# A change to a kernel

A Trainium2 kernel in Tile. Each change is traced through the code before it is run; then its result is given, and at the end why.

## The inputs

From the reference program:

~~~python
D_MODEL = 1024
BATCH = 1
SEQ = 1024
DEPTH = 1
MIX_WIDTH = D_MODEL
DIFF_WIDTH = MIX_WIDTH // 2
RET_WIDTH = MIX_WIDTH - DIFF_WIDTH
N_DIFF_HEADS = 4
DIFF_V_DIM = DIFF_WIDTH // N_DIFF_HEADS
DIFF_QK_DIM = DIFF_V_DIM // 2
N_RET_HEADS = 4
RET_V_DIM = RET_WIDTH // N_RET_HEADS
RET_QK_DIM = RET_V_DIM // 2
DIFF_QK_COLS = N_DIFF_HEADS * 2 * DIFF_QK_DIM
RET_QK_COLS = N_RET_HEADS * RET_QK_DIM
SPLIT_SIZES = (DIFF_QK_COLS, DIFF_QK_COLS, DIFF_WIDTH, RET_QK_COLS, RET_QK_COLS, RET_WIDTH, RET_WIDTH)
SPLIT_POINTS = (512, 1024, 1536, 1792, 2048, 2560)
IN_COLS = 3072
ROPE_THETA = 500000.0
ROPE_FRACTION = 4
RET_THETA = 10000.0
Q_BLOCK = 128
RET_CHUNK = 128
N_KEYS = 128
N_EXPERTS = N_KEYS * N_KEYS
PEER_HEADS = 8
PEER_TOPK = 16
PEER_KEY_DIM = 256
PEER_TOKEN_BLOCK = 128
EPS = 1e-6
kernel_name = 'hybrid_diffattn_retnet_peer_encoder'
_drawn_inputs = setup_inputs
def setup_inputs(seed: int = 0) -> dict:
    key = jax.random.key(seed)
    ks = jax.random.split(key, 16)
    f32 = jnp.float32
    nrm = jax.random.normal
    x = nrm(ks[0], (BATCH, SEQ, D_MODEL), f32)
    attn_norm_g = 1.0 + 0.02 * nrm(ks[1], (DEPTH, D_MODEL), f32)
    w_in = nrm(ks[2], (DEPTH, D_MODEL, IN_COLS), f32) * D_MODEL ** -0.5
    diff_lambda = 0.1 * nrm(ks[3], (DEPTH, 4, DIFF_QK_DIM), f32)
    diff_norm_g = 1.0 + 0.02 * nrm(ks[4], (DEPTH, DIFF_V_DIM), f32)
    gammas = 1.0 - jnp.exp2(-5.0 - jnp.arange(N_RET_HEADS, dtype=f32))
    base = jnp.log(-jnp.log(gammas))
    ret_log_decay = base[None, None, :] + 0.05 * nrm(ks[5], (DEPTH, 2, N_RET_HEADS), f32)
    ret_norm_g = 1.0 + 0.02 * nrm(ks[6], (DEPTH, N_RET_HEADS, RET_V_DIM), f32)
    w_out = nrm(ks[7], (DEPTH, MIX_WIDTH, D_MODEL), f32) * MIX_WIDTH ** -0.5
    ffn_norm_g = 1.0 + 0.02 * nrm(ks[8], (DEPTH, D_MODEL), f32)
    peer_w_query = nrm(ks[9], (DEPTH, D_MODEL, PEER_HEADS * PEER_KEY_DIM), f32) * D_MODEL ** -0.5
    peer_sub_keys = nrm(ks[10], (DEPTH, PEER_HEADS, 2, N_KEYS, PEER_KEY_DIM // 2), f32) * (PEER_KEY_DIM // 2) ** -0.5
    peer_u = nrm(ks[11], (DEPTH, N_EXPERTS, D_MODEL), f32) * D_MODEL ** -0.5
    peer_v = nrm(ks[12], (DEPTH, N_EXPERTS, D_MODEL), f32) * PEER_HEADS ** -0.5
    final_norm_g = 1.0 + 0.02 * nrm(ks[13], (D_MODEL,), f32)
    return {'x': x, 'attn_norm_g': attn_norm_g, 'w_in': w_in, 'diff_lambda': diff_lambda,
            'diff_norm_g': diff_norm_g, 'ret_log_decay': ret_log_decay, 'ret_norm_g': ret_norm_g,
            'w_out': w_out, 'ffn_norm_g': ffn_norm_g, 'peer_w_query': peer_w_query,
            'peer_sub_keys': peer_sub_keys, 'peer_u': peer_u, 'peer_v': peer_v,
            'final_norm_g': final_norm_g}
def setup_inputs(seed=0):
    import zlib
    import numpy as np
    out = dict(_drawn_inputs(seed))
    spreads = {}
    factors = {'diff_lambda': 5.582,
     'diff_norm_g': 10.19,
     'ret_norm_g': 11.058,
     'ffn_norm_g': 7.558,
     'final_norm_g': 20.765}
    for name, (base, spread) in spreads.items():
        noise = np.random.default_rng([zlib.crc32(name.encode()), seed]).standard_normal(out[name].shape)
        drawn = base * np.exp(spread * noise) if base else spread * noise
        out[name] = __import__('jax').numpy.asarray(drawn.astype(out[name].dtype))
    for name, factor in factors.items():
        out[name] = (out[name] * factor).astype(out[name].dtype)
    return out
~~~

## The kernel

This version passes the check below. Parts that the changes do not touch are left out, as marked.

~~~python
import math
from contextlib import ExitStack
import numpy as np
import concourse.bass as bass
import concourse.tile as tile
from concourse import mybir
from concourse.masks import make_identity
F32 = mybir.dt.float32
F32R = mybir.dt.float32r
I32 = mybir.dt.int32
BF16 = mybir.dt.bfloat16
U32 = mybir.dt.uint32
AF = mybir.ActivationFunctionType
ALU = mybir.AluOpType
AX = mybir.AxisListType
PSUM = bass.MemoryType.PSUM
DRAM = bass.MemoryType.DRAM
P = 128
D = 1024
T = 1024
NT = T // P
DC = D // P
EPS = 1e-6
LAMBDA_INIT = 0.8 - 0.6 * math.exp(-0.3 * 0)
HP = 16
TOPK = 16
NCAND = 80
NG = 3
SETS = {"A": list(range(NG)), "B": list(range(NG, NT))}
GB = 4
RATE = 2.0 * NG + 1
PO_BUFS = 2
GROUPS = (("rqk", 1536), ("rv", 2048), ("rg", 2560), ("dq", 0), ("dk", 512), ("dv", 1024))
def peer_layer(tc, ap, dbg=None):
    nc = tc.nc
    V, S, G, PE = nc.vector, nc.scalar, nc.gpsimd, nc.tensor
    dbg = dbg or {}
    def bc(a, shape):
        return a.to_broadcast(shape)
    def split(hi, lo, src, scale=None):
        if scale is None:
            S.activation(hi, src, AF.Copy)
            V.tensor_tensor(lo, src, hi.bitcast(F32), op=ALU.subtract)
        else:
            S.activation(hi, src, AF.Copy, scale=scale)
            V.scalar_tensor_tensor(lo, src, scale, hi.bitcast(F32), op0=ALU.mult, op1=ALU.subtract)
    def mm3(out, ah, al, bh, bl, first, last):
        PE.matmul(out, ah, bh, start=first, stop=False)
        PE.matmul(out, ah, bl, start=False, stop=False)
        PE.matmul(out, al, bh, start=False, stop=last)
    with ExitStack() as top:
        const = top.enter_context(tc.tile_pool(name="const", bufs=1))
        dram = top.enter_context(tc.tile_pool(name="dram", bufs=1, space=DRAM))
        ident = const.tile([P, P], F32, name="ident")
        make_identity(nc, ident)
        mhalf = const.tile([P, 8], F32, name="mhalf")
        V.memset(mhalf, -0.5)
        def rsqrt(out, ssq, n, tmp):
            V.tensor_scalar(tmp, ssq, 1.0 / n, EPS, op0=ALU.mult, op1=ALU.add)
            G.tensor_tensor(out, tmp, mhalf[:, : out.shape[1]], op=ALU.pow)
        qk_dr = {n_: dram.tile([4, 2, P, T], F32, name=n_ + "_dr") for n_ in ("dq", "dk")}
        v_dr = dram.tile([T, 2, 512], F32, name="v_dr")
        x1_dr = [dram.tile([P, D], F32, name=f"x1_dr{t}") for t in range(NT)]
        xn_dr = [dram.tile([P, D], F32, name=f"xn_dr{t}") for t in range(NT)]
        mixp = ExitStack()
        mx = mixp.enter_context(tc.tile_pool(name="mx", bufs=1))
        mixr = mx.tile([P, NT, 512], F32, name="mixr")
        with ExitStack() as es:
            rps = ExitStack()
            rp = rps.enter_context(tc.tile_pool(name="rp", bufs=1, side="right"))
            pa = es.enter_context(tc.tile_pool(name="pa", bufs=1))
            pw = es.enter_context(tc.tile_pool(name="pw", bufs=2))
            ps = es.enter_context(tc.tile_pool(name="pm", bufs=1, space=PSUM))
            attn_g = pa.tile([P, DC], F32, name="attn_g")
            S.dma_start(attn_g, ap["attn_g"])
            rqk = [rp.tile([P, 512], F32, name=f"rqk{t}") for t in range(NT)]
            rv = [rp.tile([P, 512], F32, name=f"rv{t}") for t in range(NT)]
            rsx = pa.tile([P, NT], F32, name="rsx")
            rsx8 = pa.tile([P, NT], F32, name="rsx8")
            tmx = pa.tile([P, NT], F32, name="tmx")
            tabs = {}
            def consts():
                for n_, w in (("cos_r", 64), ("sin_r", 64), ("cos_d", 16), ("sin_d", 16)):
                    tabs[n_] = pa.tile([P, NT, w], F32, name=n_)
                    S.dma_start(tabs[n_], ap[n_])
                lg = rp.tile([P, 8], F32, name="lg")
                S.dma_start(lg, bc(ap["ret_ld"], [P, 8]))
                dist = rp.tile([P, 2, P], F32, name="dist")
                S.dma_start(dist, ap["dist"])
                ramp = rp.tile([P, 4], F32, name="ramp")
                S.dma_start(ramp, ap["ramp"])
                ret_g = rp.tile([P, 512], F32, name="ret_g")
                S.dma_start(ret_g, bc(ap["ret_g"], [P, 512]))
                S.activation(lg, lg, AF.Exp)
                V.tensor_scalar_mul(lg, lg, -1.0)
                decT = rp.tile([P, 4, P], F32, name="decT")
                for h in range(4):
                    tb = pw.tile([P, P], F32, name="tb", bufs=1)
                    V.tensor_scalar(tb, dist[:, 1], lg[:, 4 + h:5 + h], None, op0=ALU.mult)
                    V.scalar_tensor_tensor(tb, dist[:, 0], lg[:, h:h + 1], tb, op0=ALU.mult, op1=ALU.add)
                    S.activation(decT[:, h], tb, AF.Exp)
                qkd = rp.tile([P, 4, 4], F32, name="qkd")
                for k in range(4):
                    o = 4 * (k % 2)
                    V.tensor_scalar(qkd[:, k], lg[:, o:o + 4], ramp[:, k:k + 1], None, op0=ALU.mult)
                S.activation(qkd, qkd, AF.Exp)
                cdec = rp.tile([P, 8], F32, name="cdec")
                S.activation(cdec, lg, AF.Exp, scale=float(P))
                tabs.update(ret_g=ret_g, decT=decT, qkd=qkd, cdec=cdec)
            ones = pa.tile([P, 1], F32, name="ones")
            V.memset(ones, 1.0)
            def stats(half, p):
                s = slice(4 * half, 4 * half + 4)
                V.tensor_scalar(tmx[:, s], p[:, 0, 0:4], 1.0 / D, EPS, op0=ALU.mult, op1=ALU.add)
                G.tensor_tensor(rsx[:, s], tmx[:, s], mhalf[:, 0:4], op=ALU.pow)
                V.tensor_scalar_mul(rsx8[:, s], rsx[:, s], 0.125)
            def rope(t, x, n, half, nm):
                cos, sin = tabs["cos_" + nm], tabs["sin_" + nm]
                g = x.rearrange("p (g d) -> p g d", d=64)
                w = 2 * half
                t1 = pw.tile([P, n, w], F32, name="t1" + nm)
                t2 = pw.tile([P, n, w], F32, name="t2" + nm)
                V.tensor_tensor(t1, g[:, :, 0:w], bc(cos[:, t, None, :], [P, n, w]), op=ALU.mult)
                G.tensor_tensor(t2[:, :, 0:half], g[:, :, half:w],
                                bc(sin[:, t, None, 0:half], [P, n, half]), op=ALU.mult)
                G.tensor_tensor(t2[:, :, half:w], g[:, :, 0:half],
                                bc(sin[:, t, None, half:w], [P, n, half]), op=ALU.mult)
                V.tensor_tensor(g[:, :, 0:w], t1, t2, op=ALU.add)
            def evac(nm, t, o):
                r = rsx[:, t:t + 1]
                if nm == "rqk":
                    S.activation(rqk[t][:, 0:256], o[:, 0:256], AF.Copy, scale=r)
                    S.activation(rqk[t][:, 256:512], o[:, 256:512], AF.Copy, scale=rsx8[:, t:t + 1])
                    rope(t, rqk[t], 8, 32, "r")
                elif nm == "rv":
                    S.activation(rv[t], o, AF.Copy, scale=r)
                elif nm == "rg":
                    S.activation(mixr[:, t], o, AF.Silu, scale=r)
                elif nm == "dv":
                    vs = pw.tile([P, 2, 512], F32R, name="vs")
                    split(vs[:, 0], vs[:, 1], o, r)
                    nc.sync.dma_start(v_dr[t * P:(t + 1) * P], vs.bitcast(F32))
                else:
                    qn = pw.tile([P, 512], F32, name="qn")
                    S.activation(qn, o, AF.Copy, scale=rsx8[:, t:t + 1] if nm == "dq" else r)
                    rope(t, qn, 8, 8, "d")
                    return qn
                return None
            def heads(nm, t, qn):
                p = ps.tile([P, 4, P], F32, name="tp")
                for h in range(4):
                    PE.transpose(p[:, h, :], qn[:, h * P:(h + 1) * P], ident)
                qs = pw.tile([P, 4, 2, P], F32R, name="qs")
                split(qs[:, :, 0], qs[:, :, 1], p)
                nc.sync.dma_start(qk_dr[nm].rearrange("h s p t -> p (h s) t")[:, :, t * P:(t + 1) * P],
                                  qs.rearrange("p h s t -> p (h s) t").bitcast(F32))
            st = [rp.tile([P, 4, P], F32, name=f"st{c}") for c in range(NT)]
            def retention():
                qkd, cdec, decT, ret_g = (tabs[n_] for n_ in ("qkd", "cdec", "decT", "ret_g"))
                V.memset(st[0][0:64], 0.0)
                V.memset(st[NT - 1][64:128], 0.0)
                for c in range(NT):
                    kd = pw.tile([P, 4, 2, 64], F32, name="kd")
                    k4 = rqk[c][:, 256:512].rearrange("p (h d) -> p h d", d=64)
                    for k in range(2):
                        G.tensor_tensor(kd[:, :, k, :], k4, bc(qkd[:, 2 + k, :, None], [P, 4, 64]), op=ALU.mult)
                    yield
                    u = ps.tile([P, 4, P], F32, name="ro")
                    for h in range(4):
                        PE.matmul(u[:, h, :], kd[:, h].rearrange("p s d -> p (s d)"),
                                  rv[c][:, h * P:(h + 1) * P], start=True, stop=True)
                    if c + 1 < NT:
                        S.activation(st[c + 1][0:64], u[0:64], AF.Copy)
                    if c:
                        S.activation(st[c - 1][64:128], u[64:128], AF.Copy)
                for i in range(1, NT - 1):
                    for lo, a, b, o in ((0, i, i + 1, 0), (64, NT - 1 - i, NT - 2 - i, 4)):
                        s = slice(lo, lo + 64)
                        for h in range(4):
                            V.scalar_tensor_tensor(st[b][s, h], st[a][s, h], cdec[s, o + h:o + h + 1], st[b][s, h],
# ... lines 181 to 183 left out
                for c in range(NT):
                    qd = pw.tile([P, 4, 2, 64], F32, name="qd", bufs=1)
                    q4 = rqk[c][:, 0:256].rearrange("p (h d) -> p h d", d=64)
                    for k in range(2):
                        G.tensor_tensor(qd[:, :, k, :], q4, bc(qkd[:, k, :, None], [P, 4, 64]), op=ALU.mult)
                    p = ps.tile([P, 4, P], F32, name="tp")
                    for k in range(4):
                        PE.transpose(p[:, k, :], rqk[c][:, k * P:(k + 1) * P], ident)
                    qT = pw.tile([P, 2, 2, P], F32, name="rqT", bufs=1)
                    S.activation(qT.rearrange("p a b t -> p (a b) t"), p, AF.Copy)
                    yield
                    pi = ps.tile([P, 2, 4, P], F32, name="pin")
                    for h in range(4):
                        s = slice(64 * (h % 2), 64 * (h % 2) + 64)
                        PE.matmul(pi[:, h % 2, h // 2, :], qT[s, 1, h // 2, :], qT[s, 0, h // 2, :],
                                  start=True, stop=True)
                    it = pw.tile([P, 4, P], F32, name="it", bufs=1)
                    V.tensor_tensor(it.rearrange("p (a b) t -> p b a t", b=2), pi[:, :, 0:2, :],
                                    decT.rearrange("p (a b) t -> p b a t", b=2), op=ALU.mult)
                    p = ps.tile([P, 4, P], F32, name="tp")
                    for h in range(4):
                        PE.transpose(p[:, h, :], qd[:, h].rearrange("p s d -> p (s d)"), ident)
                    qdT = pw.tile([P, 4, P], F32, name="qdT", bufs=1)
                    S.activation(qdT, p, AF.Copy)
                    yield
                    po = ps.tile([P, 4, P], F32, name="ro")
                    for h in range(4):
                        PE.matmul(po[:, h, :], it[:, h], rv[c][:, h * P:(h + 1) * P], start=True, stop=False)
                        PE.matmul(po[:, h, :], qdT[:, h], st[c][:, h], start=False, stop=True)
                    mu = pw.tile([P, 4], F32, name="mu")
                    V.reduce_sum(mu, po, axis=AX.X)
                    V.tensor_scalar_mul(mu, mu, 1.0 / P)
                    ce = pw.tile([P, 4, P], F32, name="ce")
                    V.tensor_tensor(ce, po, bc(mu[:, :, None], [P, 4, P]), op=ALU.subtract)
                    sq = pw.tile([P, 4, P], F32, name="sq", bufs=1)
                    S.activation(sq, ce, AF.Square)
                    sv = pw.tile([P, 4], F32, name="sv")
                    V.reduce_sum(sv, sq, axis=AX.X)
                    rs = pw.tile([P, 4], F32, name="rs")
                    tm = pw.tile([P, 4], F32, name="tm")
# ... lines 224 to 230 left out
            def load_x(half, squares):
                xs["h"], xs["l"] = [], []
                for c in range(DC):
                    xr = pw.tile([P, 512], F32, name="xr")
                    nc.sync.dma_start(xr, ap["xT"][c * P:(c + 1) * P, half * 512:half * 512 + 512])
                    xh = pa.tile([P, 512], F32R, name=f"xh{c}", tag=f"xh{c}")
                    xl = pa.tile([P, 512], F32R, name=f"xl{c}", tag=f"xl{c}")
                    split(xh, xl, xr, attn_g[:, c:c + 1])
                    if squares is not None:
                        sq = pw.tile([P, 512], F32, name="xsq")
                        G.tensor_tensor(sq, xr, xr, op=ALU.mult)
                        for t in range(4):
                            PE.matmul(squares[:, 0, t:t + 1], sq[:, t * P:t * P + P], ones,
                                      start=c == 0 and t == 0, stop=c == DC - 1 and t == 3)
                    xs["h"].append(xh)
                    xs["l"].append(xl)
                    yield
            order = [(1, "rqk"), (1, "rv"), (0, "rqk"), (0, "rv"), (0, "rg"), (0, "dq"), (0, "dk"), (0, "dv"),
                     (1, "rg"), (1, "dq"), (1, "dk"), (1, "dv")]
            steps, limit = 0, 26
            gidx = {n_: i for i, (n_, _) in enumerate(GROUPS)}
            ret = retention()
            credit, at_half, late = 0.0, None, []
            for gi, (half, nm) in enumerate(order):
                squares = ps.tile([P, 4, P], F32, name="ro") if gi in (0, 2) else None
                xg = iter(()) if half == at_half else load_x(half, squares)
                at_half = half
                os = [ps.tile([P, 512], F32, name="om", bufs=4) for _ in range(4)]
                for c2 in range(DC // 2):
                    for _ in range(2):
                        next(xg, None)
                    wr = pw.tile([P, 2, 512], F32, name="wr")
                    nc.sync.dma_start(wr, ap["w_in"][gidx[nm], c2])
                    wh = pw.tile([P, 2, 512], F32R, name="wh", bufs=4)
                    wl = pw.tile([P, 2, 512], F32R, name="wl", bufs=4)
# ... lines 266 to 269 left out
                    for k, tt in ks:
                        c = 2 * c2 + k
                        ts_ = slice(tt * P, tt * P + P)
                        mm3(os[tt], xs["h"][c][:, ts_], xs["l"][c][:, ts_], wh[:, k], wl[:, k], c == 0, c == DC - 1)
                    if late:
                        heads(*late.pop(0))
                    if gi >= 4:
                        credit += 1.5
                        while credit >= 1 and (gi > 8 or steps < limit):
                            credit -= 1
                            steps += 1
                            next(ret, None)
                if gi == 0:
                    consts()
                if squares is not None:
                    stats(half, squares)
                if gi == 10:
                    for _ in ret:
                        pass
                    rps.close()
                for tt in range(4):
                    t = 4 * half + tt
                    qn = evac(nm, t, os[tt])
                    if qn is not None:
                        late.append((nm, t, qn))
        kqs = ExitStack()
        pk = kqs.enter_context(tc.tile_pool(name="kq", bufs=2, side="right"))
        mixa = mixp.enter_context(tc.tile_pool(name="mxa", bufs=1)).tile([P, NT, 512], F32, name="mixa")
        wop = ExitStack()
        wo0 = wop.enter_context(tc.tile_pool(name="wo0", bufs=1))
        woh, wol = {}, {}
        def load_wo(pool, c):
            wr = wo0.tile([P, D], F32, name="wor")
            nc.sync.dma_start(wr, ap["w_out"][c * P:(c + 1) * P, :])
            woh[c] = pool.tile([P, D], F32R, name=f"woh{c}")
            wol[c] = pool.tile([P, D], F32R, name=f"wol{c}")
            split(woh[c], wol[c], wr)
        with ExitStack() as es:
            pc = es.enter_context(tc.tile_pool(name="ac", bufs=1))
            pw = es.enter_context(tc.tile_pool(name="aw", bufs=2))
            ps = es.enter_context(tc.tile_pool(name="aps", bufs=2, space=PSUM))
            lamt = pc.tile([P, 4, 64], F32, name="lamt")
            S.dma_start(lamt, bc(ap["diff_lambda"], [P, 256]).rearrange("p (a d) -> p a d", d=64))
            lpr = pc.tile([P, 2, 64], F32, name="lpr")
            l4 = lamt.rearrange("p (a b) d -> p a b d", b=2)
            V.tensor_tensor(lpr, l4[:, :, 0, :], l4[:, :, 1, :], op=ALU.mult)
            le = pc.tile([P, 2], F32, name="le")
            V.reduce_sum(le, lpr, axis=AX.X)
            S.activation(le, le, AF.Exp)
            nlam = pc.tile([P, 1], F32, name="nlam")
            V.tensor_tensor(nlam, le[:, 1:2], le[:, 0:1], op=ALU.subtract)
            V.tensor_scalar_add(nlam, nlam, -LAMBDA_INIT)
            dg = pc.tile([P, P], F32, name="dg")
            S.dma_start(dg, bc(ap["diff_g"], [P, P]))
            V.tensor_scalar_mul(dg, dg, 1.0 - LAMBDA_INIT)
            ah = [pc.tile([P, 4, 512], F32R, name=f"ah{k}", tag=f"ah{k}") for k in range(2)]
            al = [pc.tile([P, 4, 512], F32R, name=f"al{k}", tag=f"al{k}") for k in range(2)]
            kq, rc = {}, {}
            def load_kq(h):
                kt = pk.tile([P, 2, 2, T], F32R, name="kt")
                vt = pw.tile([P, 2, NT, P], F32R, name="vt")
                qt = pk.tile([P, 2, T], F32R, name="qt")
                k_dr = qk_dr["dk"][h].rearrange("s (m d) t -> d m s t", m=2)
                q_dr = qk_dr["dq"][h].rearrange("s (m d) t -> s d m t", m=2)
                for u in range(2):
                    s = slice(64 * u, 64 * u + 64)
                    nc.sync.dma_start(qt[s].bitcast(F32), q_dr[u])
                    for m in range(2):
                        nc.sync.dma_start(kt[s, m].bitcast(F32), k_dr[:, m])
                for u in range(2):
                    nc.sync.dma_start(vt[:, u].bitcast(F32), v_dr.rearrange("(t p) s c -> p s t c", p=P)[:, u, :, h * P:(h + 1) * P])
                kq[h] = kt, qt, vt
            def scores(h, g, t):
                kt, qt, _ = kq[h]
                tk = slice(g * 512 + t * P, g * 512 + t * P + P)
                if t == 0:
                    rc[h, g] = pw.tile([P, 4], F32, name="rcs", bufs=3)
                e, sm = [], []
                for m in range(2):
                    pq = ps.tile([P, T], F32, name="scp")
                    for k in range(2):
                        ks = slice(512 * k, 512 * k + 512)
                        for r in range(2):
                            PE.matmul(pq[:, ks], qt[:, m, tk], kt[:, m, r, ks], start=r == 0, stop=r == 1)
                    mxv = pw.tile([P, 1], F32, name="mxv", bufs=6)
                    V.tensor_reduce(mxv, pq, AX.X, ALU.max, negate=True)
                    em = pw.tile([P, T], F32, name="em", bufs=6)
                    se = pw.tile([P, 1], F32, name="se", bufs=6)
                    S.activation(em, pq, AF.Exp, bias=mxv, accum_out=se)
                    e.append(em)
                    sm.append(se)
                return e, sm
            def combine(h, g, t, e, sm):
                cf = pw.tile([P, 1], F32, name="cf", bufs=4)
                V.reciprocal(rc[h, g][:, t:t + 1], sm[0])
                V.reciprocal(cf, sm[1])
                V.scalar_tensor_tensor(cf, cf, sm[0], nlam, op0=ALU.mult, op1=ALU.mult)
                if t % 2:
                    V.scalar_tensor_tensor(e[0], e[1], cf, e[0], op0=ALU.mult, op1=ALU.add)
                else:
                    S.activation(e[1], e[1], AF.Copy, scale=cf)
                    G.tensor_tensor(e[0], e[0], e[1], op=ALU.add)
                return e[0]
            def turn(t, aa):
                tk = slice(t * P, t * P + P)
                for k in range(2):
                    p = ps.tile([P, 4, P], F32, name="trp", bufs=3)
                    for j in range(4):
                        PE.transpose(p[:, j, :], aa[:, (4 * k + j) * P:(4 * k + j + 1) * P], ident)
                    split(ah[k][:, :, tk], al[k][:, :, tk], p)
            def values(h):
                vt = kq[h][2]
                po = ps.tile([P, 512], F32, name="avp", bufs=1)
                for j in range(NT):
                    mm3(po, vt[:, 0, j], vt[:, 1, j], ah[j // 4][:, j % 4], al[j // 4][:, j % 4],
                        j == 0, j == NT - 1)
                oT = pw.tile([P, 512], F32, name="oT")
                S.activation(oT, po, AF.Copy)
                return oT
            def norm(h, g, oT):
                p = ps.tile([P, 4, P], F32, name="avp", bufs=1)
                for t in range(4):
                    PE.transpose(p[:, t, :], oT[:, t * P:t * P + P], ident)
                at = pw.tile([P, 4, P], F32, name="at")
                V.tensor_tensor(at, p, bc(rc[h, g][:, :, None], [P, 4, P]), op=ALU.mult)
                sq = pw.tile([P, 4, P], F32, name="asq")
                S.activation(sq, at, AF.Square)
                sv = pw.tile([P, 4], F32, name="asv")
                V.reduce_sum(sv, sq, axis=AX.X)
                rs = pw.tile([P, 4], F32, name="ars")
                tm = pw.tile([P, 4], F32, name="atm")
                rsqrt(rs, sv, P, tm)
                G.tensor_tensor(at, at, bc(rs[:, :, None], [P, 4, P]), op=ALU.mult)
                G.tensor_tensor(mixa[:, 4 * g:4 * g + 4, h * P:(h + 1) * P], at,
                                bc(dg[:, None, :], [P, 4, P]), op=ALU.mult)
            units = [(h, g, t) for h in range(4) for g in range(2) for t in range(4)]
            load_kq(0)
            sc, aas = {}, {}
            done, oT = None, None
            for u in range(-2, len(units)):
                if u + 2 < len(units):
                    sc[u + 2] = scores(*units[u + 2])
                if u >= 0:
                    h, g, t = units[u]
                    if g == 0 and t == 1 and h < 3:
                        load_kq(h + 1)
                    if u >= 20 and u % 4 == 0:
                        load_wo(wo0, (u - 20) // 4)
                    if oT is not None:
                        norm(*done, oT)
                        oT = None
                    if t == 0 and u:
                        done = units[u - 1][:2]
                        oT = values(done[0])
# ... lines 424 to 426 left out
            norm(3, 1, values(3))
        kqs.close()
        if "mix" in dbg:
            for t in range(NT):
                nc.sync.dma_start(dbg["mix"][t * P:(t + 1) * P, 0:512], mixa[:, t])
                nc.sync.dma_start(dbg["mix"][t * P:(t + 1) * P, 512:1024], mixr[:, t])
        nB = len(SETS["B"])
        wB = nB * P
        px = top.enter_context(tc.tile_pool(name="px", bufs=1, side="right"))
        nT = {"B": [px.tile([P, DC, wB], F32R, name=n_) for n_ in ("nThB", "nTlB")]}
        def turned(ps, nm, i, xn, tag):
            hs = slice(i * P, i * P + P)
            for k in range(2):
                p = ps.tile([P, 4, P], F32, name=tag)
                for j in range(4):
                    PE.transpose(p[:, j, :], xn[:, (4 * k + j) * P:(4 * k + j + 1) * P], ident)
                split(nT[nm][0][:, 4 * k:4 * k + 4, hs], nT[nm][1][:, 4 * k:4 * k + 4, hs], p)
        with ExitStack() as es:
            pc = es.enter_context(tc.tile_pool(name="oc", bufs=1))
            pw = es.enter_context(tc.tile_pool(name="ow", bufs=2))
            ps = es.enter_context(tc.tile_pool(name="ops", bufs=2, space=PSUM))
            ffn_g = pc.tile([P, D], F32, name="ffn_g")
# ... lines 449 to 452 left out
            def mixed(t):
                mh = pw.tile([P, DC, P], F32R, name="mh")
                ml = pw.tile([P, DC, P], F32R, name="ml")
                for k, m in enumerate((mixa, mixr)):
                    p = ps.tile([P, 4, P], F32, name="otp")
                    for j in range(4):
                        PE.transpose(p[:, j, :], m[:, t, j * P:(j + 1) * P], ident)
                    split(mh[:, 4 * k:4 * k + 4], ml[:, 4 * k:4 * k + 4], p)
                return mh, ml
            def project(nm, t, mh, ml):
                xt = pw.tile([P, D], F32, name="xres")
                S.dma_start(xt, ap["x"][t * P:(t + 1) * P, :])
                for k in range(2):
                    ks = slice(512 * k, 512 * k + 512)
                    o = ps.tile([P, 512], F32, name="oop", bufs=4)
                    for c in range(DC):
                        mm3(o, mh[:, c], ml[:, c], woh[c][:, ks], wol[c][:, ks], c == 0, c == DC - 1)
                    V.tensor_tensor(xt[:, ks], o, xt[:, ks], op=ALU.add)
                nc.sync.dma_start(x1_dr[t], xt)
                sv = pw.tile([P, 1], F32, name="osv")
                xn = pw.tile([P, D], F32, name="xn")
                S.activation(xn, xt, AF.Square, accum_out=sv)
                rs = pw.tile([P, 1], F32, name="ors")
                tm = pw.tile([P, 1], F32, name="otm")
                rsqrt(rs, sv, D, tm)
                V.scalar_tensor_tensor(xn, xt, rs, ffn_g, op0=ALU.mult, op1=ALU.mult)
                if nm == "A":
                    nc.sync.dma_start(xn_dr[t], xn)
                if "x1" in dbg:
                    nc.sync.dma_start(dbg["x1"][t * P:(t + 1) * P, :], xt)
                    nc.sync.dma_start(dbg["xn"][t * P:(t + 1) * P, :], xn)
                return xn
            ms = mixed(todo[0][2])
            last = None
            for u, (nm, i, t) in enumerate(todo):
                nxt = mixed(todo[u + 1][2]) if u + 1 < len(todo) else None
                xn = project(nm, t, *ms)
                if last is not None and last[0] == "B":
                    turned(ps, *last, "otp")
                last = nm, i, xn
# ... lines 493 to 496 left out
        mixp.close()
        selp = {nm: ExitStack() for nm in ("A", "B")}
        sel = {}
        for nm in ("A", "B"):
            pool = selp[nm].enter_context(tc.tile_pool(name="sel" + nm, bufs=1))
            sel[nm] = [pool.tile([P, len(SETS[nm]), 8, TOPK], F32, name=f"sel{nm}{k}") for k in range(3)]
        def experts(nm, pw, ps, wb, pq_bufs, sc_bufs):
            n = len(SETS[nm])
            parts = 1 if n <= 4 else 2
            w = n * P // parts
            iot = pw.tile([P, TOPK, TOPK], BF16, name="iot", bufs=1)
            G.iota(iot, pattern=[[1, TOPK], [0, TOPK]], base=0, channel_multiplier=0,
                   allow_small_or_imprecise_dtypes=True)
            def top16(vals, idxs, s, n, nm):
                V.max(vals[:, 0:8], s)
                V.max_index(idxs[:, 0:8], vals[:, 0:8], s)
                s2 = pw.tile([P, n], F32, name="s2" + nm)
                V.match_replace(s2, vals[:, 0:8], s, -3.4e38)
                V.max(vals[:, 8:16], s2)
                V.max_index(idxs[:, 8:16], vals[:, 8:16], s2)
            def pairs(tv):
                cs = pw.tile([P, n, NCAND], F32, name="cs")
                V.tensor_tensor(cs[:, :, 0:16], bc(tv[:, :, 0, 0:1], [P, n, 16]), tv[:, :, 1, :], op=ALU.add)
                G.tensor_tensor(cs[:, :, 16:72].rearrange("p n (r w) -> p n r w", w=8),
                                bc(tv[:, :, 0, 1:8, None], [P, n, 7, 8]),
                                bc(tv[:, :, 1, None, 0:8], [P, n, 7, 8]), op=ALU.add)
                V.tensor_tensor(cs[:, :, 72:80], tv[:, :, 0, 8:16], bc(tv[:, :, 1, 0:1], [P, n, 8]), op=ALU.add)
                return cs
            def choose(h, cs, ti):
                tif = pw.tile([P, n, 2, TOPK], BF16, name="tif")
                V.tensor_copy(tif.rearrange("p n a k -> p (n a k)"), ti.rearrange("p n a k -> p (n a k)"))
                bv = pw.tile([P, n, TOPK], F32, name="bv")
                bp = pw.tile([P, n, TOPK], U32, name="bp")
# ... lines 530 to 532 left out
                r8 = pw.tile([P, n, TOPK], U32, name="r8")
                V.tensor_scalar(f(r8), f(bp), 3, None, op0=ALU.logical_shift_right)
                ex = pw.tile([P, n, TOPK], F32, name="ex")
                V.tensor_scalar(f(ex), f(bp), 72.0, 0.0, op0=ALU.subtract, op1=ALU.max)
                tw = pw.tile([P, n, TOPK], F32, name="tw")
                V.tensor_scalar(f(tw), f(r8), 1.0, 0.0, op0=ALU.subtract, op1=ALU.max)
                row = pw.tile([P, n, TOPK], BF16, name="row")
                V.tensor_tensor(f(row), f(tw), f(ex), op=ALU.add)
                tc_ = pw.tile([P, n, TOPK], F32, name="tc_")
                V.scalar_tensor_tensor(f(tc_), f(r8), 2.0, f(r8), op0=ALU.is_ge, op1=ALU.mult)
                V.scalar_tensor_tensor(f(tc_), f(tc_), -8.0, f(bp), op0=ALU.mult, op1=ALU.add)
                col = pw.tile([P, n, TOPK], BF16, name="col")
                V.tensor_tensor(f(col), f(tc_), f(ex), op=ALU.subtract)
                sh = [P, n, TOPK, TOPK]
                for a, pl in ((0, row), (1, col)):
                    eq = pw.tile(sh, BF16, name="eq")
# ... lines 549 to 554 left out
                be = pw.tile([P, n, TOPK], F32, name="be")
                V.tensor_tensor(be, bv, bc(bv[:, :, 0:1], [P, n, TOPK]), op=ALU.subtract)
                S.activation(be, be, AF.Exp)
                sm = pw.tile([P, n], F32, name="gsm")
# ... lines 559 to 561 left out
            def query(hp):
                wr = pw.tile([P, 9, P], F32, name="wqr", bufs=wb)
                nc.sync.dma_start(wr, ap["wq"][hp])
                wh = pw.tile([P, 9, P], F32R, name="wqh", bufs=wb)
                wl = pw.tile([P, 9, P], F32R, name="wql", bufs=wb)
                S.activation(wh, wr, AF.Copy)
                G.tensor_tensor(wl, wr, wh.bitcast(F32), op=ALU.subtract)
                qh = pw.tile([P, n * P], F32R, name="pqh")
                ql = pw.tile([P, n * P], F32R, name="pql")
                for r in range(parts):
                    cs_ = slice(r * w, r * w + w)
                    pq = ps.tile([P, w], F32, name="pq", bufs=pq_bufs)
                    for c in range(DC):
# ... lines 575 to 578 left out
            for hp in range(HP):
                if hp % 2 == 0:
                    tv = pw.tile([P, n, 2, TOPK], F32, name="tv")
                    ti = pw.tile([P, n, 2, TOPK], U32, name="ti")
                qh, ql, wh, wl = cur
                if wb > 1:
                    cur = query(hp + 1) if hp + 1 < HP else None
                yield
                sc = ps.tile([P, n, P], F32, name="psc", bufs=sc_bufs)
                for t in range(n):
                    s = slice(t * P, t * P + P)
                    mm3(sc[:, t], qh[:, s], ql[:, s], wh[:, 8], wl[:, 8], True, True)
                if wb == 1 and hp + 1 < HP:
                    cur = query(hp + 1)
                for t in range(n):
# ... lines 594 to 600 left out
        with ExitStack() as es:
            pw = es.enter_context(tc.tile_pool(name="sw", bufs=2))
            ps = es.enter_context(tc.tile_pool(name="sps", bufs=2, space=PSUM))
            for _ in experts("B", pw, ps, 2, 3, 2):
                pass
        g_dr = dram.tile([P, P, wB], F32, name="g_dr")
        with ExitStack() as es:
            pc = es.enter_context(tc.tile_pool(name="gc", bufs=1))
            pw = es.enter_context(tc.tile_pool(name="gw", bufs=2))
            ps = es.enter_context(tc.tile_pool(name="gps", bufs=2, space=PSUM))
            iop = pc.tile([P, P, 8], BF16, name="iop")
            G.iota(iop, pattern=[[1, P], [0, 8]], base=0, channel_multiplier=0, allow_small_or_imprecise_dtypes=True)
            for i in range(nB):
                pT = ps.tile([P, 3, P], F32, name="gtp")
                for k in range(3):
                    PE.transpose(pT[:, k], sel["B"][k][:, i].rearrange("p h k -> p (h k)"), ident)
                kT = pw.tile([P, 2, P], BF16, name="kT", bufs=1)
                V.tensor_copy(kT, pT[:, 0:2])
                gT = pw.tile([P, P], F32, name="gT", bufs=1)
                V.tensor_copy(gT, pT[:, 2])
                stg = pw.tile([P, P, P], F32, name="stg")
                for q in range(0, P, 8):
                    oh = []
                    for k in range(2):
                        o8 = pw.tile([P, P, 8], BF16, name=f"oh{k}")
                        V.tensor_tensor(o8, iop, bc(kT[:, k, None, q:q + 8], [P, P, 8]), op=ALU.is_equal)
                        oh.append(o8.rearrange("p n t -> p t n"))
                    bo = pw.tile([P, 8, P], F32, name="bo")
                    S.activation(bo, oh[1], AF.Copy)
                    ao = pw.tile([P, 8, P], F32, name="ao")
                    if q // 8 % 5:
                        G.tensor_tensor(ao, oh[0], bc(gT[:, q:q + 8, None], [P, 8, P]), op=ALU.mult)
                    else:
                        for j in range(8):
                            S.activation(ao[:, j], oh[0][:, j], AF.Copy, scale=gT[:, q + j:q + j + 1])
                    for u in range(0, 8, 4):
                        pg = ps.tile([P, 4, P], F32, name="pg", bufs=5)
# ... lines 638 to 640 left out
                        if u:
                            V.tensor_copy(dst, src)
                        else:
                            S.activation(dst, src, AF.Copy)
                for k in range(2):
                    nc.sync.dma_start(g_dr.rearrange("a b t -> b a t")[:, 64 * k:64 * k + 64, i * P:(i + 1) * P],
                                      stg[:, 64 * k:64 * k + 64])
        selp["B"].close()
        top.push(selp["A"])
        pools = {}
        def tail(t, o):
            gp = pools["gp"]
            x1 = gp.tile([P, D], F32, name="x1f")
            nc.sync.dma_start(x1, x1_dr[t])
            V.tensor_tensor(x1, x1, o, op=ALU.add)
            y = gp.tile([P, D], F32, name="junk")
            sv = gp.tile([P, 1], F32, name="fsv", bufs=2)
            S.activation(y, x1, AF.Square, accum_out=sv)
            rs = gp.tile([P, 1], F32, name="frs", bufs=2)
            tm = gp.tile([P, 1], F32, name="ftm", bufs=2)
            rsqrt(rs, sv, D, tm)
            V.scalar_tensor_tensor(x1, x1, rs, pools["fin_g"], op0=ALU.mult, op1=ALU.mult)
            nc.sync.dma_start(ap["y"][t * P:(t + 1) * P, :], x1)
        def gather_tiles(ps):
            with tc.tile_pool(name="se", bufs=1, side="right") as pe:
                n = len(SETS["A"])
                nT["A"] = [pe.tile([P, DC, n * P], F32R, name=n_) for n_ in ("nThA", "nTlA")]
                for i, t in enumerate(SETS["A"]):
                    xn = pe.tile([P, D], F32, name="xna")
                    nc.sync.dma_start(xn, xn_dr[t])
                    turned(ps, "A", i, xn, "ea")
                    yield 2
                for _ in experts("A", pe, ps, 1, 1, 1):
                    yield 6
            if "ea" in dbg:
                for nm in ("A",):
                    for i, t in enumerate(SETS[nm]):
                        for k, o in enumerate(("ea", "eb", "gate")):
                            nc.sync.dma_start(dbg[o][t * P:(t + 1) * P, :],
                                              sel[nm][k][:, i].rearrange("p h k -> p (h k)"))
            gp = pools["gp"] = top.enter_context(tc.tile_pool(name="gp", bufs=1, side="right"))
            pools["fin_g"] = gp.tile([P, D], F32, name="fin_g")
            S.dma_start(pools["fin_g"], bc(ap["fin_g"], [P, D]))
            def rows(table, idx):
                u = gp.tile([P, D], F32, name="rows", bufs=6)
                G.indirect_dma_start(out=u, out_offset=None, in_=table,
                                     in_offset=bass.IndirectOffsetOnAxis(ap=idx, axis=0))
                return u
            for i, t in enumerate(SETS["A"]):
                xn = gp.tile([P, D], F32, name="xng")
                nc.sync.dma_start(xn, xn_dr[t])
                ei, ej, gt = [s[:, i].rearrange("p h k -> p (h k)") for s in sel["A"]]
                idx = gp.tile([P, P], I32, name="idx")
                V.scalar_tensor_tensor(idx, ei, float(P), ej, op0=ALU.mult, op1=ALU.add)
                act = gp.tile([P, P], F32, name="act")
                for k in range(P):
                    u = rows(ap["peer_u"], idx[:, k:k + 1])
                    junk = gp.tile([P, D], F32, name="junk")
# ... lines 699 to 703 left out
                o = gp.tile([P, D], F32, name="gacc")
                for k in range(P):
                    v = rows(ap["peer_v"], idx[:, k:k + 1])
                    if k:
                        V.scalar_tensor_tensor(o, v, act[:, k:k + 1], o, op0=ALU.mult, op1=ALU.add)
                    else:
                        V.tensor_scalar(o, v, act[:, 0:1], None, op0=ALU.mult)
                    yield 1
                tail(t, o)
        with ExitStack() as es:
            pc = es.enter_context(tc.tile_pool(name="dc", bufs=1))
            pd = es.enter_context(tc.tile_pool(name="dw", bufs=2))
            ps = es.enter_context(tc.tile_pool(name="dps", bufs=1, space=PSUM))
            nh, nl = nT["B"]
            parts = 1 if nB <= 4 else 2
            w = wB // parts
            acc = [pc.tile([P, D], F32, name=f"acc{i}") for i in range(nB)]
            gen = gather_tiles(ps)
            due = [0.0]
            def gathers(n):
                due[0] += n
                while due[0] >= 1:
                    c = next(gen, None)
                    if c is None:
                        break
                    due[0] -= c
            def down(a):
                ur = pd.tile([P, DC, P], F32, name="ur")
                nc.sync.dma_start(ur, ap["ut"][a])
                uh = pd.tile([P, DC, P], F32R, name="uh")
                ul = pd.tile([P, DC, P], F32R, name="ul")
                S.activation(uh, ur, AF.Copy)
                G.tensor_tensor(ul, ur, uh.bitcast(F32), op=ALU.subtract)
                gt = pd.tile([P, wB], F32, name="gt")
                nc.sync.dma_start(gt, g_dr[a])
                hf = pd.tile([P, wB], F32, name="hf", bufs=1)
                for r in range(parts):
                    cs = slice(r * w, r * w + w)
                    pa = ps.tile([P, w], F32, name="pa", bufs=3)
                    for c in range(DC):
# ... lines 744 to 746 left out
                hh = pd.tile([P, wB], F32R, name="hh", bufs=GB + 1)
                hl = pd.tile([P, wB], F32R, name="hl", bufs=GB + 1)
                split(hh, hl, gt)
                return hh, hl
            def up(g, hs):
                for k in range(2):
                    ks = slice(512 * k, 512 * k + 512)
                    vs = []
                    for i in range(GB):
                        vr = pd.tile([P, 512], F32, name="vr")
                        a = g * GB + i
                        nc.sync.dma_start(vr, ap["peer_v"][a * P:(a + 1) * P, ks])
                        vh = pd.tile([P, 512], F32R, name="vh", bufs=GB + 2)
                        vl = pd.tile([P, 512], F32R, name="vl", bufs=GB + 2)
# ... lines 761 to 763 left out
                    for t in range(nB):
                        ts_ = slice(t * P, t * P + P)
                        po = ps.tile([P, 512], F32, name="po", bufs=PO_BUFS)
                        for i in range(GB):
                            mm3(po, hs[i][0][:, ts_], hs[i][1][:, ts_], vs[i][0], vs[i][1], i == 0, i == GB - 1)
                        if g:
                            V.tensor_tensor(acc[t][:, ks], po, acc[t][:, ks], op=ALU.add)
                        else:
                            V.tensor_copy(acc[t][:, ks], po)
                    gathers(RATE * GB / 4)
            hs = []
            for a in range(P):
                hs.append(down(a))
                gathers(RATE / 2)
                if a and a % GB == 0:
                    up(a // GB - 1, hs[:GB])
                    hs = hs[GB:]
# ... lines 781 to 785 left out
def host(inputs):
# ... lines 787 to 793 left out
    def table(inv):
        a = (pos[:, None] * inv[None, :]).astype(np.float64)
        c, s = np.cos(a), np.sin(a)
        r = [np.concatenate([c, c], 1), np.concatenate([-s, s], 1)]
        return [np.ascontiguousarray(m.astype(np.float32).reshape(NT, P, -1).transpose(1, 0, 2)) for m in r]
    cos_d, sin_d = table(inv_d)
    cos_r, sin_r = table(inv_r)
# ... lines 801 to 817 left out
def kernel(**inputs):
    import concourse.bacc as _bacc
    from concourse.bass_utils import run_bass_kernel_spmd as _run
    nc = _bacc.Bacc("TRN2", target_bir_lowering=False, num_devices=1)
    arrays = host(inputs)
    ap = {n: nc.dram_tensor(n, a.shape, mybir.dt.from_np(a.dtype), kind="ExternalInput").ap()
          for n, a in arrays.items()}
    ap["y"] = nc.dram_tensor("out_0_dram", (T, D), F32, kind="ExternalOutput").ap()
    with tile.TileContext(nc) as tc:
        peer_layer(tc, ap)
    r = _run(nc, [arrays], core_ids=[0])
    return np.asarray(r.results[0]["out_0_dram"]).reshape(1, T, D)
~~~

## The check

Each version is built for the chip and then run in the instruction-level simulator with its race detector on. The run must end, and the outputs must be finite and agree with the reference within bounds. A version can fail by a data race, a semaphore race, a deadlock, NaN or inf, wrong values, a read of memory that it has not written, or a refusal by the build. The simulator fills memory that was never written with NaN and refuses most reads of bytes that still belong to an earlier tile. Tile gives a tile its slot at its first write; tiles of one tag take their slots in the order in which the code first writes them, while other ready work may be reordered; a deadlock over slots is found when the kernel is built. The race detector takes semaphore waits and drains, with what follows from them, as order. Queue order serves between TensorE's matmuls and transposes, except in the row-tile case below; on another engine it does not order a compute instruction's write after an earlier compute instruction's read, whatever the distance. It also counts as data races, when nothing orders them, two engines on one PSUM bank and 32-partition quadrant, reads included; two matmuls from different row tiles of one tiling mode into one bank and quadrant; and two Pool instructions in which different Q7 cores both read or both write the same 16 partitions, the cores being counted from each operand's start partition. A wait on an engine's compute instruction covers its earlier compute instructions. Most reads of SBUF or PSUM bytes last written under another tensor's name are refused, padding included.

## Change 1, to the kernel above

~~~diff
--- before.py
+++ after.py
@@ -65,6 +65,21 @@
         mixp = ExitStack()
         mx = mixp.enter_context(tc.tile_pool(name="mx", bufs=1))
         mixr = mx.tile([P, NT, 512], F32, name="mixr")
+        kq = {}
+        def load_k(h):
+            kt = pk.tile([P, 2, 2, T], F32R, name="kt")
+            qt = [pk.tile([P, 2, 512], F32R, name=f"qt{g}") for g in range(2)]
+            k_dr = qk_dr["dk"][h].rearrange("s (m d) t -> d m s t", m=2)
+            for u in range(2):
+                s = slice(64 * u, 64 * u + 64)
+                for m in range(2):
+                    nc.sync.dma_start(kt[s, m].bitcast(F32), k_dr[:, m])
+            kq[h] = kt, qt
+        def load_q(h, g):
+            q_dr = qk_dr["dq"][h].rearrange("s (m d) t -> s d m t", m=2)
+            for u in range(2):
+                s = slice(64 * u, 64 * u + 64)
+                nc.sync.dma_start(kq[h][1][g][s].bitcast(F32), q_dr[u][:, :, g * 512:g * 512 + 512])
         with ExitStack() as es:
             rps = ExitStack()
             rp = rps.enter_context(tc.tile_pool(name="rp", bufs=1, side="right"))
@@ -245,14 +260,13 @@
                     xs["h"].append(xh)
                     xs["l"].append(xl)
                     yield
-            order = [(1, "rqk"), (1, "rv"), (0, "rqk"), (0, "rv"), (0, "rg"), (0, "dq"), (0, "dk"), (0, "dv"),
-                     (1, "rg"), (1, "dq"), (1, "dk"), (1, "dv")]
-            steps, limit = 0, 26
+            order = [(1, "rqk"), (1, "rv"), (1, "rg"), (0, "rqk"), (0, "rv"), (0, "rg"), (0, "dq"), (0, "dk"), (0, "dv"),
+                     (1, "dk"), (1, "dq"), (1, "dv")]
             gidx = {n_: i for i, (n_, _) in enumerate(GROUPS)}
             ret = retention()
             credit, at_half, late = 0.0, None, []
             for gi, (half, nm) in enumerate(order):
-                squares = ps.tile([P, 4, P], F32, name="ro") if gi in (0, 2) else None
+                squares = ps.tile([P, 4, P], F32, name="ro") if gi in (0, 3) else None
                 xg = iter(()) if half == at_half else load_x(half, squares)
                 at_half = half
                 os = [ps.tile([P, 512], F32, name="om", bufs=4) for _ in range(4)]
@@ -273,11 +287,10 @@
                         mm3(os[tt], xs["h"][c][:, ts_], xs["l"][c][:, ts_], wh[:, k], wl[:, k], c == 0, c == DC - 1)
                     if late:
                         heads(*late.pop(0))
-                    if gi >= 4:
-                        credit += 1.5
-                        while credit >= 1 and (gi > 8 or steps < limit):
+                    if gi >= 5:
+                        credit += 1.5 if gi > 5 else 1.0
+                        while credit >= 1:
                             credit -= 1
-                            steps += 1
                             next(ret, None)
                 if gi == 0:
                     consts()
@@ -287,13 +300,15 @@
                     for _ in ret:
                         pass
                     rps.close()
+                    kqs = ExitStack()
+                    pk = kqs.enter_context(tc.tile_pool(name="kq", bufs=2, side="right"))
+                    load_k(0)
+                    load_q(0, 0)
                 for tt in range(4):
                     t = 4 * half + tt
                     qn = evac(nm, t, os[tt])
                     if qn is not None:
                         late.append((nm, t, qn))
-        kqs = ExitStack()
-        pk = kqs.enter_context(tc.tile_pool(name="kq", bufs=2, side="right"))
         mixa = mixp.enter_context(tc.tile_pool(name="mxa", bufs=1)).tile([P, NT, 512], F32, name="mixa")
         wop = ExitStack()
         wo0 = wop.enter_context(tc.tile_pool(name="wo0", bufs=1))
@@ -324,24 +339,15 @@
             V.tensor_scalar_mul(dg, dg, 1.0 - LAMBDA_INIT)
             ah = [pc.tile([P, 4, 512], F32R, name=f"ah{k}", tag=f"ah{k}") for k in range(2)]
             al = [pc.tile([P, 4, 512], F32R, name=f"al{k}", tag=f"al{k}") for k in range(2)]
-            kq, rc = {}, {}
-            def load_kq(h):
-                kt = pk.tile([P, 2, 2, T], F32R, name="kt")
-                vt = pw.tile([P, 2, NT, P], F32R, name="vt")
-                qt = pk.tile([P, 2, T], F32R, name="qt")
-                k_dr = qk_dr["dk"][h].rearrange("s (m d) t -> d m s t", m=2)
-                q_dr = qk_dr["dq"][h].rearrange("s (m d) t -> s d m t", m=2)
+            vts, rc = {}, {}
+            def load_v(h):
+                vts[h] = pw.tile([P, 2, NT, P], F32R, name="vt")
                 for u in range(2):
-                    s = slice(64 * u, 64 * u + 64)
-                    nc.sync.dma_start(qt[s].bitcast(F32), q_dr[u])
-                    for m in range(2):
-                        nc.sync.dma_start(kt[s, m].bitcast(F32), k_dr[:, m])
-                for u in range(2):
-                    nc.sync.dma_start(vt[:, u].bitcast(F32), v_dr.rearrange("(t p) s c -> p s t c", p=P)[:, u, :, h * P:(h + 1) * P])
-                kq[h] = kt, qt, vt
+                    nc.sync.dma_start(vts[h][:, u].bitcast(F32),
+                                      v_dr.rearrange("(t p) s c -> p s t c", p=P)[:, u, :, h * P:(h + 1) * P])
             def scores(h, g, t):
-                kt, qt, _ = kq[h]
-                tk = slice(g * 512 + t * P, g * 512 + t * P + P)
+                kt, qt = kq[h][0], kq[h][1][g]
+                tk = slice(t * P, t * P + P)
                 if t == 0:
                     rc[h, g] = pw.tile([P, 4], F32, name="rcs", bufs=3)
                 e, sm = [], []
@@ -378,7 +384,7 @@
                         PE.transpose(p[:, j, :], aa[:, (4 * k + j) * P:(4 * k + j + 1) * P], ident)
                     split(ah[k][:, :, tk], al[k][:, :, tk], p)
             def values(h):
-                vt = kq[h][2]
+                vt = vts[h]
                 po = ps.tile([P, 512], F32, name="avp", bufs=1)
                 for j in range(NT):
                     mm3(po, vt[:, 0, j], vt[:, 1, j], ah[j // 4][:, j % 4], al[j // 4][:, j % 4],
@@ -403,7 +409,8 @@
                 G.tensor_tensor(mixa[:, 4 * g:4 * g + 4, h * P:(h + 1) * P], at,
                                 bc(dg[:, None, :], [P, 4, P]), op=ALU.mult)
             units = [(h, g, t) for h in range(4) for g in range(2) for t in range(4)]
-            load_kq(0)
+            load_q(0, 1)
+            load_v(0)
             sc, aas = {}, {}
             done, oT = None, None
             for u in range(-2, len(units)):
@@ -412,7 +419,10 @@
                 if u >= 0:
                     h, g, t = units[u]
                     if g == 0 and t == 1 and h < 3:
-                        load_kq(h + 1)
+                        load_k(h + 1)
+                        load_q(h + 1, 0)
+                        load_q(h + 1, 1)
+                        load_v(h + 1)
                     if u >= 20 and u % 4 == 0:
                         load_wo(wo0, (u - 20) // 4)
                     if oT is not None:
~~~

### Trace

**Step 1. The hunks in order.**
- Hunk 1 hoists `kq = {}` and adds `load_k` and `load_q`. Tag `kt` is unchanged at [P,2,2,T]; `qt` becomes `qt0` and `qt1`, each [P,2,512].
- Hunk 2 permutes `order`, drops `steps, limit`, and moves the second `squares` from gi 2 to gi 3 (PSUM tag `ro`).
- Hunk 3 starts retention credit at gi 5, 1.0 there and 1.5 later, with no cap.
- Hunk 4 opens pool `kq` (right side) at gi 10 after `rps.close()`, then calls `load_k(0)` and `load_q(0, 0)`. The later opening is removed.
- Hunk 5 replaces `load_kq` by `load_v` and `vts`; `scores` uses a slice local to a 512-wide tile.
- Hunks 6 to 8 switch `values` to `vts`, and the prefetch to four calls.

**Step 2. Names.** Can `load_k` resolve `pk`? `pk` and `kqs` are assigned in `peer_layer` itself, the scope enclosing both closures, and the assignment at gi 10 precedes `load_k(0)`. The last trip is gi 11, so gi 10 is always reached before `kqs.close()`. `kq` is filled by `load_k` before `load_q` indexes `kq[h][1][g]`. Lines 424 to 426 are unseen; nothing is assumed of them.

**Step 3. Order and row statistics.** The new list is 0 (1,rqk), 1 (1,rv), 2 (1,rg), 3 (0,rqk), 4 (0,rv), 5 (0,rg), 6 (0,dq), 7 (0,dk), 8 (0,dv), 9 (1,dk), 10 (1,dq), 11 (1,dv). All twelve half/group pairs occur once. `load_x` runs at gi 0, 3 and 9. At gi 0 the squares give `rsx[:, 4:8]`, at gi 3 `rsx[:, 0:4]`, both through `stats` before that trip's `evac`. gi 2 reads columns 4 to 7, written at gi 0. gi 9 reloads half 1 without squares, and its `rsx` columns persist in `pa`. `consts()` at gi 0 precedes the first `rope`. No scale is read before its write.

**Step 4. PSUM.** `om` takes 4 banks, `ro` 1, `tp` 1, and `pin` [P,2,4,P] 4 KiB, 2 banks: 8 in all. Can the gi 3 `squares` tile sit in `ro` while retention wants it? Retention's first `next(ret, None)` is at gi 5, after `stats` has read the squares at gi 3. The single `ro` slot is therefore requested later in code than its last squares reader.

**Step 5. Retention inputs.** Credit gives 4 calls in gi 5 and 6 in each of gi 6 to 10, then `for _ in ret: pass`. The first call needs `rqk[0]` (gi 3). The second uses `rv[0]` (gi 4), `kd` and `st`; both halves of `rqk` and `rv` exist by the end of gi 4.

What did `limit` protect? Formerly the half-1 `rg` group came at gi 8, so outputs could not reach `mixr[:, 4]` earlier. Now half 1 of `mixr` is written at gi 2 and half 0 at gi 5's `evac`. The four calls inside gi 5 stay within the first loop, which has eight yields, so no output step precedes that `evac`. The tail of `retention` is left out, but every tile of `mixr` is written before the output loop begins, whatever that tail reads. At gi 11 the generator is exhausted; `next(ret, None)` returns and `credit -= 1` ends the while.

**Step 6. Are the DRAM rows written before the early loads?** `load_k(0)` reads all 1024 columns of `qk_dr["dk"][0]`. The (0,dk) items enter `late` at gi 7's end, and the four c2 trips of gi 8 pop them, one each. The (1,dk) items enter at gi 9 and are popped in gi 10's four trips, before the `gi == 10` branch. All eight writes precede the read in code.

`load_q(0, 0)` reads dq columns 0 to 511. Their items enter at gi 6 and pop during gi 7. The (1,dq) items enter at gi 10, after the load, and pop in gi 11, writing columns 512 to 1023: disjoint bytes. `load_q(0, 1)` stands after the loop, when all four are written. The swap of dk and dq in half 1 is what makes the first placement right.

Do the DMAs order themselves? The Trainium skill's DMA page says a shared queue does not order a dependent DMA; a completion wait is required. `qk_dr` is a pool tile, so its write-read dependency is tracked and yields that wait.

**Step 7. Space at gi 10.** `kq` now coexists with `pa` and `pw`. `rp` held `rqk` 16384, `rv` 16384, `st` 16384, `dist` 1024, `ret_g` 2048, `decT` 2048 and small ones: above 53 KiB. `kq` holds `kt` 2 × 16384 and `qt0`, `qt1` 2 × 4096 each: 49152 bytes, 48 KiB. It fits in what `rp` vacates beside the same left pools. In the attention phase `kq` is the old size, 32768 + 2 × 8192.

Do stacks cross? `rp` leaves the right before `kq` enters it. `es` closes left pools `pa` and `pw` while `kq` stays on the right, and `kqs.close()` still precedes `px`.

**Step 8. Reused bytes and stale readers.** Does anything read `rp` after the close? gi 10 `evac` is dq: `rsx8`, `cos_d`, `sin_d`, all in `pa`. gi 11 is dv: `rsx`. Retention has been drained. The new `kt` writes wait for the releases of the `rp` tiles, whose accessors are all earlier in code. `kt[s, m]` for u, m in 0, 1 covers 128 partitions and both m; `qt[g][s]` covers both halves of the partitions. No byte of a former name remains under a read.

**Step 9. Cycles over slots.** Could `load_k(0)` block something it awaits? It awaits retention and the dk heads; their producers stand earlier, and none needs a gi 11 weight load. The `qn` tag with 2 buffers for 4 pending tiles appears in consecutive dk→dq groups: `qn` 2 needs heads 0, which depends only on `qn` 0, `tp` and `qs`, so it is ready work that can precede blocked matmuls. The old sequence had two such consecutive q/k groups, so the shape is the same count.

In attention, `kt`, `qt0` and `qt1` of h+1 load at unit 8h+1. For h=1 they reuse h=0's slots, whose last scores (unit 7) were issued at u=5. `vt` of h=2 reuses vt 0, last read by `values(0)` at u=8, before u=9. For h=2, u=17, the same spacing holds.

**Step 10. Slices.** `q_dr[u]` is [64,2,1024], cut to [64,2,512], matching `qt[g][s]`. `scores` for (0,1,3) reads `qt1[:, m, 384:512]`, columns 896 to 1023 of the sequence, as the old `g * 512 + t * P` did. K=128 on both operands, N=512 per bank of `scp`. The first trips u=-2 and -1 score (0,0,0) and (0,0,1), using `qt0`, loaded at gi 10.

**Step 11. Weighing.** No fault was met. The riskiest new access is the early `load_k(0)` read of `qk_dr["dk"]`, closed by `heads(*late.pop(0))` running four times in gi 10 before the branch, and by the release of `rp` ahead of the `kt` write. The forecast is a pass; residual doubt lies in scheduling around the earlier pool opening.

Verdict before the run: it passes the check (chance of passing: 87 in 100).

### Result

The version passed the check.

## Why change 1 passed

A near version produced NaN or inf:

~~~text
NonfiniteError: dq_dr_67 has 65536 nan elements, 100%
~~~

From that version to this one:

~~~diff
--- before.py
+++ after.py
@@ -67,18 +67,18 @@
         mixr = mx.tile([P, NT, 512], F32, name="mixr")
         kq = {}
-        def load_kq(h):
+        def load_k(h):
             kt = pk.tile([P, 2, 2, T], F32R, name="kt")
             qt = [pk.tile([P, 2, 512], F32R, name=f"qt{g}") for g in range(2)]
             k_dr = qk_dr["dk"][h].rearrange("s (m d) t -> d m s t", m=2)
-            q_dr = qk_dr["dq"][h].rearrange("s (m d) t -> s d m t", m=2)
             for u in range(2):
                 s = slice(64 * u, 64 * u + 64)
                 for m in range(2):
                     nc.sync.dma_start(kt[s, m].bitcast(F32), k_dr[:, m])
-            for g in range(2):
-                for u in range(2):
-                    s = slice(64 * u, 64 * u + 64)
-                    nc.sync.dma_start(qt[g][s].bitcast(F32), q_dr[u][:, :, g * 512:g * 512 + 512])
             kq[h] = kt, qt
+        def load_q(h, g):
+            q_dr = qk_dr["dq"][h].rearrange("s (m d) t -> s d m t", m=2)
+            for u in range(2):
+                s = slice(64 * u, 64 * u + 64)
+                nc.sync.dma_start(kq[h][1][g][s].bitcast(F32), q_dr[u][:, :, g * 512:g * 512 + 512])
         with ExitStack() as es:
             rps = ExitStack()
@@ -303,5 +303,6 @@
                     kqs = ExitStack()
                     pk = kqs.enter_context(tc.tile_pool(name="kq", bufs=2, side="right"))
-                    load_kq(0)
+                    load_k(0)
+                    load_q(0, 0)
                 for tt in range(4):
                     t = 4 * half + tt
@@ -409,4 +410,5 @@
                                 bc(dg[:, None, :], [P, 4, P]), op=ALU.mult)
             units = [(h, g, t) for h in range(4) for g in range(2) for t in range(4)]
+            load_q(0, 1)
             load_v(0)
             sc, aas = {}, {}
@@ -418,5 +420,7 @@
                     h, g, t = units[u]
                     if g == 0 and t == 1 and h < 3:
-                        load_kq(h + 1)
+                        load_k(h + 1)
+                        load_q(h + 1, 0)
+                        load_q(h + 1, 1)
                         load_v(h + 1)
                     if u >= 20 and u % 4 == 0:
~~~

The change could most easily have broken at the early load: at `gi == 10` the pool `kq` opens and DMAs read `qk_dr` while half of `dq` is not yet produced. The items of `(1, "dq")` enter `late` after that branch, and `heads(*late.pop(0))` writes their columns 512 to 1023 during gi 11.

This version issues only `load_k(0)` and `load_q(0, 0)` there. All `dk` items were popped by the end of gi 10's four trips, and the first half of `dq` by the end of gi 7. `load_q(0, 1)` stands after the loop, behind the last four pops.

The near version called `load_kq(0)` at that spot, which also read `q_dr[u][:, :, g * 512:g * 512 + 512]` for g = 1. That slice is 64 × 2 × 512 = 65536 elements, none of them written, and the message reports exactly `65536 nan elements, 100%` in `dq_dr_67`. Which u is not named; u = 0 is likely.

The rule comes from the code and the checker's statement: a DMA traced ahead of its producer has no earlier write to wait for, and the simulator fills memory that was never written with NaN. What the near version would return on a chip: not run.

The trace in hindsight. The forecast was right. Step 6 decided it: it placed the four `(1,dq)` writes in gi 11, after the early load, and found `load_q(0, 0)` disjoint from them.

Step 9's line "For h=1 they reuse h=0's slots" holds when read with the sentence before it, as the load of h+1 = 2. Pool `kq` has `bufs=2`, so head 1, loaded at u=1, takes the second slots; head 2, loaded at u=9, reuses head 0's, whose last scores were issued at u=5.

Recounted and correct: 8 PSUM banks, 4 then 6 retention calls per group, 49152 bytes for `kq`, `rp` above 53 KiB.

Step 9's `qn` argument leans on the left-out lines that set `ks` and on the old sequence; the pass settles that slot doubt, and the doubt over opening the pool early.

To carry over. When a load from a DRAM tile moves ahead of the end of its producer loop, count for each column range the trip that issues the last write, deferred queues such as `late` included, and check that the load stands after it in code.
